# Reordered modulation sums in the front block, first-norm interleaving on the vector engine, one weight split moved off GpSimd, and output-weight and token load order in the middle block

A Trainium2 kernel in raw Bass, reviewed for correctness before it was run.

## The reference

~~~python
import jax, jax.numpy as jnp
from jax import lax
import numpy as np
D_MODEL = 1024
BATCH = 1
SEQ = 1024
DEPTH = 1
ATT_HEADS = 8
ATT_HEAD_DIM = 64
ATT_WIDTH = ATT_HEADS * ATT_HEAD_DIM
Q_BLOCK = 128
FORGET_BIAS_CENTER = 2.0
GM_GROUPS = 4
GM_GROUP_DIM = 128
GM_WIDTH = GM_GROUPS * GM_GROUP_DIM
GM_CHUNK = 128
PEER_HEADS = 8
PEER_KEY_DIM = 256
PEER_HALF = PEER_KEY_DIM // 2
N_KEYS = 128
N_EXPERTS = N_KEYS * N_KEYS
PEER_TOPK = 16
PEER_TOK_BLOCK = 128
IN_COLS = 3 * ATT_WIDTH + ATT_HEADS + 2 * GM_WIDTH + 2 * D_MODEL
SPLIT_POINTS = (ATT_WIDTH, 2 * ATT_WIDTH, 3 * ATT_WIDTH, 3 * ATT_WIDTH + ATT_HEADS,
                3 * ATT_WIDTH + ATT_HEADS + 2 * GM_WIDTH,
                3 * ATT_WIDTH + ATT_HEADS + 2 * GM_WIDTH + D_MODEL)
EPS = 1e-6
kernel_name = "fox_gmlp_peer_adaln_hybrid"
def rmsnorm(x, g):
    xf = x.astype(jnp.float32)
    y = xf * lax.rsqrt(jnp.mean(xf * xf, axis=-1, keepdims=True) + EPS)
    return (y * g.astype(jnp.float32)).astype(x.dtype)
def layernorm(x, g):
    xf = x.astype(jnp.float32)
    mu = jnp.mean(xf, axis=-1, keepdims=True)
    var = jnp.mean(jnp.square(xf - mu), axis=-1, keepdims=True)
    return ((xf - mu) * lax.rsqrt(var + EPS) * g.astype(jnp.float32)).astype(x.dtype)
def modulate(h, shift, scale):
    return h * (1.0 + scale[:, None, :]) + shift[:, None, :]
def fox_attention(q, k, v, log_f):
    B, S, H, Dh = q.shape
    nb = S // Q_BLOCK
    cum = jnp.cumsum(log_f.astype(jnp.float32), axis=1)
    cum_k = jnp.transpose(cum, (0, 2, 1))
    k_pos = jnp.arange(S)
    q_blocks = q.reshape(B, nb, Q_BLOCK, H, Dh).transpose(1, 0, 2, 3, 4)
    cq_blocks = cum_k.reshape(B, H, nb, Q_BLOCK).transpose(2, 0, 1, 3)
    starts = jnp.arange(nb) * Q_BLOCK
    scale = ATT_HEAD_DIM ** -0.5
    def one_block(args):
        q_blk, cq_blk, start = args
        s = jnp.einsum('bqhd,bkhd->bhqk', q_blk, k).astype(jnp.float32) * scale
        s = s + cq_blk[..., :, None] - cum_k[..., None, :]
        q_pos = start + jnp.arange(Q_BLOCK)
        causal = q_pos[:, None] >= k_pos[None, :]
        s = jnp.where(causal[None, None], s, -jnp.inf)
        p = jax.nn.softmax(s, axis=-1).astype(v.dtype)
        return jnp.einsum('bhqk,bkhd->bqhd', p, v)
    out = lax.map(one_block, (q_blocks, cq_blocks, starts))
    return out.transpose(1, 0, 2, 3, 4).reshape(B, S, H * Dh)
def gmlp_spatial_gating(z, ln_g, w_s, b_s):
    B, S, _ = z.shape
    u, v = jnp.split(z, 2, axis=-1)
    v = layernorm(v, ln_g)
    nc = S // GM_CHUNK
    v = v.reshape(B, nc, GM_CHUNK, GM_GROUPS, GM_GROUP_DIM)
    tril = jnp.tril(jnp.ones((GM_CHUNK, GM_CHUNK), dtype=bool))
    w = jnp.where(tril[None], w_s, jnp.zeros_like(w_s))
    mixed = jnp.einsum('gts,bcsgd->bctgd', w, v) + b_s.T[None, None, :, :, None]
    return u * mixed.reshape(B, S, GM_WIDTH)
def peer(h, w_query, sub_keys, expert_u, expert_v):
    B, S, D = h.shape
    n = B * S
    hf = h.reshape(n, D)
    q = (hf @ w_query).reshape(n, PEER_HEADS, 2, PEER_HALF)
    scores = jnp.einsum('nhpd,hpkd->nhpk', q, sub_keys).astype(jnp.float32)
    s_top, i_top = lax.top_k(scores, PEER_TOPK)
    cand_s = (s_top[:, :, 0, :, None] + s_top[:, :, 1, None, :]).reshape(n, PEER_HEADS, PEER_TOPK * PEER_TOPK)
    cand_i = (i_top[:, :, 0, :, None] * N_KEYS + i_top[:, :, 1, None, :]).reshape(n, PEER_HEADS, PEER_TOPK * PEER_TOPK)
    best_s, best_pos = lax.top_k(cand_s, PEER_TOPK)
    idx = jnp.take_along_axis(cand_i, best_pos, axis=-1)
    gates = jax.nn.softmax(best_s, axis=-1).astype(h.dtype)
    nblk = n // PEER_TOK_BLOCK
    def one_block(args):
        h_blk, idx_blk, g_blk = args
        u = jnp.take(expert_u, idx_blk, axis=0)
        act = jax.nn.gelu(jnp.einsum('thkd,td->thk', u, h_blk))
        vv = jnp.take(expert_v, idx_blk, axis=0)
        return jnp.einsum('thk,thkd->td', g_blk * act, vv)
    out = lax.map(one_block, (hf.reshape(nblk, PEER_TOK_BLOCK, D),
                              idx.reshape(nblk, PEER_TOK_BLOCK, PEER_HEADS, PEER_TOPK),
                              gates.reshape(nblk, PEER_TOK_BLOCK, PEER_HEADS, PEER_TOPK)))
    return out.reshape(B, S, D)
def setup_inputs(seed: int = 0) -> dict:
    key = jax.random.key(seed)
    ks = jax.random.split(key, 20)
    nrm = jax.random.normal
    L, D = DEPTH, D_MODEL
    return {
        "x": nrm(ks[0], (BATCH, SEQ, D), jnp.float32),
        "c": nrm(ks[1], (BATCH, D), jnp.float32),
        "w_mod": nrm(ks[2], (L, D, 6 * D), jnp.float32) * (0.5 * D ** -0.5),
        "b_mod": nrm(ks[3], (L, 6 * D), jnp.float32) * 0.02,
        "norm1_g": 1.0 + 0.05 * nrm(ks[4], (L, D), jnp.float32),
        "w_in": nrm(ks[5], (L, D, IN_COLS), jnp.float32) * D ** -0.5,
        "b_forget": FORGET_BIAS_CENTER + 0.5 * nrm(ks[6], (L, ATT_HEADS), jnp.float32),
        "ln_v_g": 1.0 + 0.05 * nrm(ks[7], (L, GM_WIDTH), jnp.float32),
        "w_spatial": nrm(ks[8], (L, GM_GROUPS, GM_CHUNK, GM_CHUNK), jnp.float32) * GM_CHUNK ** -0.5,
        "b_spatial": 1.0 + 0.1 * nrm(ks[9], (L, GM_GROUPS, GM_CHUNK), jnp.float32),
        "w_branch_a": nrm(ks[10], (L, ATT_WIDTH, D), jnp.float32) * ATT_WIDTH ** -0.5,
        "w_branch_b": nrm(ks[11], (L, GM_WIDTH, D), jnp.float32) * GM_WIDTH ** -0.5,
        "w_out": nrm(ks[12], (L, D, D), jnp.float32) * D ** -0.5,
        "norm2_g": 1.0 + 0.05 * nrm(ks[13], (L, D), jnp.float32),
        "w_query": nrm(ks[14], (L, D, PEER_HEADS * PEER_KEY_DIM), jnp.float32) * D ** -0.5,
        "sub_keys": nrm(ks[15], (L, PEER_HEADS, 2, N_KEYS, PEER_HALF), jnp.float32) * PEER_HALF ** -0.5,
        "expert_u": nrm(ks[16], (L, N_EXPERTS, D), jnp.float32) * D ** -0.5,
        "expert_v": nrm(ks[17], (L, N_EXPERTS, D), jnp.float32) * PEER_HEADS ** -0.5,
        "final_g": 1.0 + 0.05 * nrm(ks[18], (D,), jnp.float32),
    }
def reference(x, c, w_mod, b_mod, norm1_g, w_in, b_forget, ln_v_g, w_spatial, b_spatial,
              w_branch_a, w_branch_b, w_out, norm2_g, w_query, sub_keys, expert_u, expert_v,
              final_g):
    B, S, D = x.shape
    for l in range(DEPTH):
        mod = jax.nn.silu(c) @ w_mod[l] + b_mod[l]
        sh1, sc1, g1, sh2, sc2, g2 = jnp.split(mod, 6, axis=-1)
        h = modulate(rmsnorm(x, norm1_g[l]), sh1, sc1)
        proj = h @ w_in[l]
        q, k, v, f_logit, z, gate_a, gate_b = jnp.split(proj, SPLIT_POINTS, axis=-1)
        log_f = jax.nn.log_sigmoid(f_logit + b_forget[l])
        y_a = fox_attention(q.reshape(B, S, ATT_HEADS, ATT_HEAD_DIM),
                            k.reshape(B, S, ATT_HEADS, ATT_HEAD_DIM),
                            v.reshape(B, S, ATT_HEADS, ATT_HEAD_DIM), log_f)
        y_b = gmlp_spatial_gating(jax.nn.gelu(z), ln_v_g[l], w_spatial[l], b_spatial[l])
        merged = (jax.nn.sigmoid(gate_a) * (y_a @ w_branch_a[l])
                  + jax.nn.sigmoid(gate_b) * (y_b @ w_branch_b[l]))
        x = x + g1[:, None, :] * (merged @ w_out[l])
        h2 = modulate(rmsnorm(x, norm2_g[l]), sh2, sc2)
        x = x + g2[:, None, :] * peer(h2, w_query[l], sub_keys[l], expert_u[l], expert_v[l])
    return rmsnorm(x, final_g)
_drawn_inputs = setup_inputs
def setup_inputs(seed=0):
    import zlib
    import numpy as np
    out = dict(_drawn_inputs(seed))
    spreads = {}
    factors = {'b_mod': 3.358,
     'norm1_g': 4.522,
     'b_forget': 2.716,
     'ln_v_g': 8.0,
     'b_spatial': 4.318,
     'norm2_g': 14.066}
    for name, (base, spread) in spreads.items():
        noise = np.random.default_rng([zlib.crc32(name.encode()), seed]).standard_normal(out[name].shape)
        drawn = base * np.exp(spread * noise) if base else spread * noise
        out[name] = __import__('jax').numpy.asarray(drawn.astype(out[name].dtype))
    for name, factor in factors.items():
        out[name] = (out[name] * factor).astype(out[name].dtype)
    return out
~~~

## The kernel before

This version passed the check below.

Parts that the change does not touch are left out, as marked.

~~~python
from contextlib import ExitStack
import concourse.bass as bass
from concourse import mybir
F32 = mybir.dt.float32
F32R = mybir.dt.float32r
BF16 = mybir.dt.bfloat16
F16 = mybir.dt.float16
U32 = mybir.dt.uint32
ALU = mybir.AluOpType
ACT = mybir.ActivationFunctionType
AX = mybir.AxisListType
P = 128
D = 1024
SEQ = 1024
KD = D // P
TT = SEQ // P
HALF = 512
NH, DH = 8, 64
AW = NH * DH
GG, GD = 4, 128
GW = GG * GD
PH, TOPK, NKEYS = 8, 16, 128
PHALF = 128
NEXP = NKEYS * NKEYS
EPS = 1e-6
CW = 256
COL_K, COL_V, COL_F = AW, 2 * AW, 3 * AW
COL_U = 3 * AW + NH
COL_GV = COL_U + GW
COL_GATE = COL_U + 2 * GW
GATHERED = 3
DENSE = SEQ - GATHERED * P
HD = DENSE // 2
NEG = -1e30
LOWEST = -3.0e38
KB = 1024
BASE = 20992
RETRIEVE = "retrieve"
KEEP = 16512
class Core:
    def __init__(self, nc, ctx):
# ... lines 42 to 44 left out
        self.psum = ctx.enter_context(nc.psum_tensor("psum", [P, 8, HALF], F32))
        self.bank = [self.psum[:, n, :] for n in range(8)]
    def sem(self, name, lasting=False):
        stack, sems = {False: (self.early, self.early_sems), RETRIEVE: (self.second, self.second_sems)}.get(lasting, (None, None))
        s = (stack or self.ctx).enter_context(self.nc.semaphore(name))
# ... lines 50 to 76 left out
    def dram(self, name, shape, dt=F32):
        return self.nc.dram_tensor(name, shape, dt, kind="Internal").ap()
# ... lines 79 to 93 left out
class WeightRing:
# ... lines 95 to 110 left out
    def split_hi(self, nc, act, s, i, unit, parts=1):
        act.wait_ge(self.loaded[s], (i + 1) * 16 * parts)
        act.wait_ge(self.products, unit + 1)
        nc.scalar.activation(self.halves[s].hi[:], self.raw[s][:], ACT.Copy).then_inc(self.hi_done[s], 1)
    def split_lo(self, unit_of, eng, s, i, unit):
        eng.wait_ge(self.hi_done[s], i + 2)
        eng.wait_ge(self.products, unit + 1)
# ... lines 118 to 140 left out
def finish_mod(nc, dve, t, columns, a, b, g, first, end, scale, shift):
    cols = slice(first * KD, end * KD)
    nc.vector.tensor_tensor(t.mod[:, cols], columns, t.b_mod[:, cols], ALU.add)
    dve.drain()
    nc.vector.scalar_tensor_tensor(out=a[:], in0=t.mod[:, scale * KD:(scale + 1) * KD], scalar=1.0, in1=g,
                                   op0=ALU.add, op1=ALU.mult)
    nc.vector.tensor_copy(b[:], t.mod[:, shift * KD:(shift + 1) * KD])
    return dve.drain()
class Norm:
# ... lines 150 to 157 left out
    ACT_TILES, DVE_TILES = ((0, 1, 2), (4, 5)), ((3,), (6, 7))
# ... lines 159 to 183 left out
class Begin:
# ... lines 185 to 195 left out
    def turn(self, pe, n):
# ... lines 197 to 199 left out
        for k in range(4):
            last = self.nc.tensor.transpose(self.core.bank[2 + n % 2][:, k * P:(k + 1) * P], self.sk[:, 4 * n + k, :], self.t.ident[:])
        last.then_inc(self.sk_turned, 1)
    def query(self, pe, j):
# ... lines 204 to 211 left out
    def copy(self, act, n):
        act.wait_ge(self.sk_turned, n + 1)
        self.nc.scalar.activation(self.sk_t[:, 4 * n:4 * n + 4, :].rearrange("d a k -> d (a k)"), self.core.bank[2 + n % 2],
                                  ACT.Copy).then_inc(self.sc_copied, 1)
    def split_lo(self, dve):
        dve.sem_inc(self.ring.lo_done[0], 1)
        self.ring.split_lo(self.nc.vector, dve, 0, 0, 0)
class Middle:
    U = 8
    NC = D // CW
# ... lines 222 to 263 left out
    def load_gates(self, sp, c, b):
# ... lines 265 to 267 left out
        sp.dma_start(self.gate[b][:], self.gates[c * CW + b * P:c * CW + (b + 1) * P]).then_inc(self.gate_in[b], 16)
    def load_out(self, sp, c):
        if c < 2:
            sp.wait_ge(self.hi_done, c + 3)
            sp.wait_ge(self.lo_done, c + 3)
        else:
            sp.wait_ge(self.out_hi, c - 1)
            self.out_lo_ready(sp, c - 2)
        at = self.out_columns(c) * CW
        sp.dma_start(self.raw[c % 2][:], self.w_out[0, :, at:at + CW].rearrange("(k p) n -> p k n", p=P)).then_inc(
            self.out_loaded[c % 2], 16)
    def load_x(self, sp, tile):
        k = tile % 3
        if tile >= 3:
            sp.wait_ge(self.x2_stored[k], tile // 3 * 16)
            sp.wait_ge(self.xn_done, tile - 2)
        sp.dma_start(self.xs[k][:], self.x[tile * P:(tile + 1) * P, :]).then_inc(self.x_in[k], 16)
    def sync(self, sp):
        for c in range(1, self.NC):
            if c >= 2:
                self.load_merge(sp, c)
            for b in range(2):
                self.load_gates(sp, c, b)
        self.load_out(sp, 0)
        self.load_out(sp, 1)
        sp.wait_ge(self.products, self.U * self.NC)
        sp.dma_start(self.g1[:], self.t.gate_rows[0:1, :].to_broadcast([P, D])).then_inc(self.g_in, 16)
        for tile in range(3):
            self.load_x(sp, tile)
        self.load_out(sp, 2)
        self.load_out(sp, 3)
        sp.wait_ge(self.gate_used, 2 * 2 * self.NC)
        self.begin.sync(sp)
        for tile in range(TT):
            k = tile % 3
            sp.wait_ge(self.x2_done, tile + 1)
            sp.dma_start(self.x2_dram[tile * P:(tile + 1) * P, :], self.xs[k][:]).then_inc(self.x2_stored[k], 16)
            if 1 <= tile <= TT - 3:
                self.load_x(sp, tile + 2)
    def sync_end(self, sp):
        for k in range(3):
            sp.wait_ge(self.x2_stored[k], len(range(k, TT, 3)) * 16)
    def split_hi(self, act, c):
        act.wait_ge(self.loaded[c % 2], (c // 2 + 1) * 32)
        if c >= 2:
            act.wait_ge(self.products, self.U * (c - 1))
        k = slice(0, KD if c else 4)
        self.nc.scalar.activation(self.halves[c % 2].hi[:, k], self.raw[c % 2][:, k], ACT.Copy).then_inc(self.hi_done, 1)
    def split_first_hi(self, act, weighed, done):
        act.wait_ge(self.loaded[0], 32)
        act.wait_ge(weighed, done)
        self.nc.scalar.activation(self.first.hi[:], self.raw[0][:, 4:8], ACT.Copy).then_inc(self.first_split, 1)
# ... lines 320 to 323 left out
    def open_gate(self, act, c, b):
        act.wait_ge(self.gate_in[b], (c + 1) * 16)
        self.nc.scalar.activation(self.gate[b][:], self.gate[b][:], ACT.Sigmoid).then_inc(self.gate_open, 1)
    def split_lo(self, eng, unit_of, c):
        eng.wait_ge(self.hi_done, c + 1)
        if c >= 2:
# ... lines 330 to 401 left out
    def vector(self, dve):
# ... lines 403 to 414 left out
        def normed(tile):
# ... lines 416 to 423 left out
            nc.vector.tensor_scalar(self.xn[tile % 2][:], self.xs[tile % 3][:], self.rstd[:, at], None, ALU.mult).then_inc(self.xn_done, 1)
        def halve(tile):
            cols = slice(tile * P, (tile + 1) * P)
            dve.wait_ge(self.affine, tile + 1)
            split(nc, self.h2.hi[:, :, cols], self.h2.lo[:, :, cols], self.tmp[tile % 2][:]).then_inc(self.halved, 1)
        dve.wait_ge(self.g_in, 16)
        for tile in range(TT + 1):
            if tile < TT:
                add_up(tile)
            if tile >= 1 and tile != 1:
                halve(tile - 1)
            if tile < TT:
                normed(tile)
            if tile == 1:
                halve(0)
            if tile == 3:
                dve.drain()
                self.begin.split_lo(dve)
    def merge_ops(self, n):
        c, b, half, side = self.units[n]
# ... lines 444 to 467 left out
    def tensor(self, pe):
# ... lines 469 to 471 left out
        def turn(tile):
# ... lines 473 to 475 left out
            for k in range(KD):
                last = nc.tensor.transpose(self.core.bank[4 + 2 * (tile % 2) + k // 4][:, (k % 4) * P:(k % 4 + 1) * P],
                                           self.xn[tile % 2][:, k * P:(k + 1) * P], self.t.ident[:])
            last.then_inc(self.turned, 1)
        pe.wait_ge(self.gate_used, 2 * 2 * self.NC - 1)
# ... lines 481 to 513 left out
    def gpsimd(self, pool):
        for c in range(2, self.NC):
            self.split_lo(pool, self.nc.gpsimd, c)
        self.split_out_lo(pool, self.nc.gpsimd, 0)
def front(nc, core, t, x, c_in, b_mod, norm1_g, norm2_g, ln_v_g, b_forget, norm, ring, ring_g, w_in, w_mod, w_spatial, b_spatial,
          h, u_t, gv, v, yb_hi, yb_lo, y, middle, retrieve_ahead):
    staged = [core.at(f"pj_staged{k}", 160 + 2 * k, [P, HALF]) for k in range(4)]
    wm = [core.at(f"gm_wm{s}", 168 + 8 * s, [P, KD, CW]) for s in range(2)]
    column_sum = [core.at(f"gm_column_sum{s}", 184 + s, [P, CW]) for s in range(2)]
    tmp = [core.at(f"gm_tmp{k}", 186 + 2 * k, [P, 4, P]) for k in range(2)]
    ws, ws_t = core.at("gm_ws", 186, [P, GG, P]), core.at("gm_ws_t", 190, [P, GG, P])
    bs = core.at("gm_bs", 192, [P, GG, P])
    stats, mv = core.at("gm_stats", 194, [P, TT, 6]), core.at("gm_mv", 194.25, [P, TT, 2])
    root, rstd = core.at("gm_root", 194.375, [P, TT]), core.at("gm_rstd", 194.5, [P, TT])
    z, e = core.at("gm_z", 195, [P, SEQ]), core.at("gm_e", 199, [P, SEQ])
    rows8 = core.at("gm_rows8", 192, [KD, 2, P])
    ones = t.tri[:, P - 1:P]
    rows = core.at("pr_rows", 100, [P, P])
    pr_wm = [core.at(f"pr_wm{g}", kb, [P, KD, HALF]) for g, kb in enumerate((0, 32, 16, 48))]
    pr_sum = core.at("pr_sum", 101, [P, HALF + CW])
    pr_row = core.at("pr_row", 104, [1, HALF])
    wm_first = [core.at(f"gm_wm_first{s}", 80 + 8 * s, [P, KD, CW]) for s in range(2)]
    NSMALL = 4 * KD + 6 * KD + GG - KD
    R_B, R_1, R_2, R_L = KD, 7 * KD, 8 * KD, 9 * KD
    assert NSMALL == R_L + GG
    MOD_COLS = 2 * P
    rows_in, bf_in, consts, cols_ready = core.sem("pr_rows_in"), core.sem("pr_bf_in"), core.sem("pr_consts"), core.sem("pr_cols_ready")
    cols_done, silu_done, idsem, pr_multiplied, pr_summed, a_ready, row_product, row_done = (
        core.sem(f"pr_{n}") for n in ("cols_done", "silu_done", "id", "multiplied", "summed", "a_ready", "row_product", "row_done"))
    x_in, pr_wm_in = core.sems("pr_x_in", 2), core.sems("pr_wm_in", 4)
    norm_units = [(k, half) for part in range(2) for half in range(2) for k in range(part * KD // 2, (part + 1) * KD // 2)]
    staged_r = [core.at(f"pj_staged_r{k}", 160 + 2 * k, [P, HALF], F32R) for k in range(4)]
    stored, qk_hi = core.sems("pj_stored", 4, True), core.sem("pj_qk_hi")
    ws_in, bs_in, wm_in = core.sem("gm_ws_in"), core.sem("gm_bs_in"), core.sems("gm_wm_in", 2)
    turned, var_done, root_done, wt_done, vn_done, mixed, read = (
        core.sem(f"gm_{n}") for n in ("turned", "var_done", "root_done", "wt_done", "vn_done", "mixed", "read"))
    nz_done, ln_done, cum_done, decay_stored, gates_stored = (
        core.sem(f"gm_{n}") for n in ("nz_done", "ln_done", "cum_done", "decay_stored", "gates_stored"))
    multiplied, summed, gates_ready, gates_turned, rows_ready = (
        core.sem(f"gm_{n}") for n in ("multiplied", "summed", "gates_ready", "gates_turned", "rows_ready"))
    groups = [("u", COL_U, 2, 4), ("gv", COL_GV, 2, TT), ("f", COL_F, 1, 2), ("v", COL_V, 2, TT), ("qk", 0, 4, 4)]
    slots = [(kind, col + CW * c, c, per) for kind, col, n, per in groups for c in range(n)]
    first = [sum(slot[3] for slot in slots[:n]) for n in range(len(slots) + 1)]
    at_slot = {kind: [n for n, slot in enumerate(slots) if slot[0] == kind][-1] for kind, _, _, _ in groups}
    GV, F, V, LAST = at_slot["gv"], at_slot["f"], at_slot["v"], len(slots) - 1
    TILES = 4 * D // CW
# ... lines 560 to 563 left out
    QK, QK_USES, GATE_SLOTS = V + 1, 8, 2 * D // P
# ... lines 565 to 580 left out
    UNITS, PAIRS = NH * TT, NH * TT // 2
    AHEAD_GATES = 2
# ... lines 583 to 596 left out
    units = [(g, half) for g in range(GG) for half in range(2)]
    def free_at(n):
        return first[n - 1] + ring.FREE if n else 0
    with nc.Block() as block:
        @block.sync
        def _(sp):
# ... lines 603 to 617 left out
            def load_pieces(g):
                part, which = g // 2, g % 2
                col = which * D + part * HALF
                for kh in range(2):
                    n = 2 * g + kh
                    if n >= 4:
                        sp.wait_ge(pr_wm_in[n - 4], 16)
                    sp.dma_start(pr_wm[g][:, kh * 4:kh * 4 + 4, :], w_mod[0, kh * HALF:(kh + 1) * HALF, col:col + HALF].rearrange(
                        "(k p) n -> p k n", p=P)).then_inc(pr_wm_in[n % 4], 16)
            def load_tokens(half):
# ... lines 628 to 653 left out
            def load_gate(n):
                if n >= 1:
                    sp.wait_ge(ring_g.hi_done[(n - 1) % 2], (n - 1) // 2 + 2)
                    sp.wait_ge(ring_g.lo_done[(n - 1) % 2], (n - 1) // 2 + 2)
                col = COL_GATE + n * P
                sp.dma_start(ring_g.raw[n % 2][:], w_in[0, :, col:col + P].rearrange("(k p) n -> p k n", p=P)).then_inc(
                    ring_g.loaded[n % 2], 16)
            def load_head(hd):
# ... lines 662 to 706 left out
        def _(dve):
# ... lines 708 to 710 left out
            dve.wait_ge(consts, 3)
            nc.vector.tensor_copy(t.ident_bf[:], t.ident[:])
            dve.wait_ge(cols_ready, 1)
            nc.vector.tensor_copy(t.cols[:, 0:NSMALL], core.bank[0][:, 0:NSMALL])
            dve.drain().then_inc(cols_done, 1)
            nc.vector.tensor_copy(t.lnv[:], t.cols[:, R_L:NSMALL])
            dve.wait_ge(silu_done, 1)
            ring.split_lo(nc.vector, dve, 0, 0, 0)
            def mod_columns(g, ks):
                first_col, to = ((0, pr_sum[:, 0:HALF]), (CW, pr_sum[:, HALF:HALF + CW]))[g % 2]
                for k in ks:
                    if k % 4 == 0:
                        n = 2 * g + k // 4
                        dve.wait_ge(pr_wm_in[n % 4], 16 * (n // 4 + 1))
                    src = pr_wm[g][:, k, first_col:HALF]
                    if k == 0:
                        last = nc.vector.tensor_scalar(to, src, t.silu_c[:, 0:1], None, ALU.mult)
                    else:
                        dve.drain()
                        last = nc.vector.scalar_tensor_tensor(out=to, in0=src, scalar=t.silu_c[:, k:k + 1], in1=to,
                                                              op0=ALU.mult, op1=ALU.add)
                if ks[-1] == KD - 1:
                    last.then_inc(pr_multiplied, 1)
            def finish_part(part):
                ks = slice(part * KD // 2, (part + 1) * KD // 2)
                both = lambda v: v.rearrange("p (w k) -> p w k", w=2)
                dve.wait_ge(pr_summed, part + 1)
                nc.vector.tensor_tensor(both(t.mod[:, 0:2 * KD])[:, :, ks], both(core.bank[7][:, MOD_COLS:MOD_COLS + KD]),
                                        both(t.b_mod[:, 0:2 * KD])[:, :, ks], ALU.add)
                dve.drain()
                nc.vector.scalar_tensor_tensor(out=t.a1[:, ks], in0=both(t.mod[:, 0:2 * KD])[:, 1, ks], scalar=1.0, in1=t.norm1_g[:, ks],
                                               op0=ALU.add, op1=ALU.mult)
                nc.vector.tensor_copy(t.b1[:, ks], both(t.mod[:, 0:2 * KD])[:, 0, ks])
                dve.drain().then_inc(a_ready, 1)
            def halve(n):
                k, half = norm_units[n]
                to = slice(half * HALF, (half + 1) * HALF)
                dve.wait_ge(norm.affine, n + 1)
                if n < 4:
                    split(nc, h.hi[:, k, to], h.lo[:, k, to], norm.tmp[n % 4][:]).then_inc(norm.halved, 1)
                else:
                    nc.vector.tensor_tensor(h.lo[:, k, to], norm.tmp[n % 4][:], h.hi[:, k, to].bitcast(F32),
                                            ALU.subtract).then_inc(norm.halved, 1)
            mod_columns(0, range(KD))
            norm.invert(nc, dve, 0)
            mod_columns(1, range(4))
            norm.scale_by_vector(nc, dve, 0)
            mod_columns(1, range(4, KD))
            finish_part(0)
            for n in range(4):
                halve(n)
            mod_columns(2, range(4))
            norm.invert(nc, dve, 1)
            norm.scale_by_vector(nc, dve, 1)
            mod_columns(2, range(4, KD))
            for n in range(4):
                halve(4 + n)
                mod_columns(3, range(2 * n, 2 * n + 2))
            finish_part(1)
            for n in range(8, 16):
                halve(n)
            def mod_tile(m):
                dve.wait_ge(wm_in[m % 2], (m // 2 + 1) * 16)
                if m >= 2:
                    dve.wait_ge(summed, m - 1)
                to, src = column_sum[m % 2][:], wm_first[m] if m < 2 else wm[m % 2]
                nc.vector.tensor_scalar(to, src[:, 0, :], t.silu_c[:, 0:1], None, ALU.mult)
                for k in range(1, KD):
                    dve.drain()
                    last = nc.vector.scalar_tensor_tensor(out=to, in0=src[:, k, :], scalar=t.silu_c[:, k:k + 1], in1=to,
                                                          op0=ALU.mult, op1=ALU.add)
                last.then_inc(multiplied, 1)
            def variances():
                dve.wait_ge(ring.evicted, first[GV + 1] + ring.FREE)
                for c in range(TT):
                    nc.vector.bn_stats(stats[:, c, :], gv[:, c, :])
                dve.drain()
                for c in range(TT):
                    nc.vector.bn_aggr(mv[:, c, :], stats[:, c, :])
                dve.drain()
# ... lines 791 to 804 left out
            def decays():
# ... lines 806 to 808 left out
                dve.drain()
                nc.vector.tensor_tensor_scan(e[0:NH, :], ones[0:NH, :].to_broadcast([NH, SEQ]), z[0:NH, :], 0.0,
                                             ALU.mult, ALU.add)
                dve.drain()
# ... lines 813 to 836 left out
            for n in range(len(slots)):
                if n >= 2:
                    ring.split_lo(nc.vector, dve, n % 2, n // 2, free_at(n))
                if n == GV + 2:
                    variances()
# ... lines 842 to 854 left out
            def split_gate(n):
                if n == 0:
                    dve.wait_ge(ring.products, ring.produced(first[LAST] - 1))
                ring_g.split_lo(nc.vector, dve, n % 2, n // 2, 2 * n - 1 if n >= 2 else 0)
            split_gate(0)
            for k in (6, 7):
# ... lines 861 to 940 left out
            middle.weigh(dve, 0)
            middle.split_lo(dve, nc.vector, 0)
            fold(PAIRS - 2)
            lower_y(2)
# ... lines 945 to 949 left out
            middle.weigh(dve, 2)
            middle.weigh(dve, 3)
            middle.split_lo(dve, nc.vector, 1)
            middle.vector(dve)
        @block.tensor
        def _(pe):
            pe.sem_inc(ring.products, ring.FREE + 1)
            pe.sem_inc(ring_g.products, ring_g.FREE + 1)
            pe.wait_ge(rows_in, 5 * 16)
            pe.wait_ge(consts, 3)
            nc.tensor.transpose(core.bank[0][:, 0:NSMALL], rows[0:NSMALL, :], t.ident[0:NSMALL, 0:NSMALL]).then_inc(cols_ready, 1)
            pe.wait_ge(silu_done, 1)
            def row_products(g, kh):
                n = 2 * g + kh
                pe.wait_ge(pr_wm_in[n % 4], 16 * (n // 4 + 1))
                for k in range(kh * 4, kh * 4 + 4):
                    last = nc.tensor.matmul(core.bank[7][0:1, 0:CW], t.silu_c[:, k:k + 1], pr_wm[g][:, k, 0:CW],
                                            start=k == 0, stop=k == KD - 1)
                if kh == 1:
                    last.then_inc(row_product, 1)
            def mod_sums(part):
                to = core.bank[7][:, MOD_COLS:MOD_COLS + KD]
                pe.wait_ge(row_done, part + 1)
                for b in range(2):
                    at = part * CW + b * P
                    nc.tensor.transpose(to[:, 4 + b:5 + b], pr_row[0:1, at:at + P], t.ident[0:1, 0:1])
                pe.wait_ge(pr_multiplied, 2 * part + 2)
                for b, col in enumerate((0, 1, 2, 3, 6, 7)):
                    last = nc.tensor.matmul(to[:, col:col + 1], pr_sum[:, b * P:(b + 1) * P], ones, start=True, stop=True)
                last.then_inc(pr_summed, 1)
            def turn(n):
                k, half = norm_units[n]
                norm.scaled(pe, half)
                if n >= 3:
                    pe.wait_ge(norm.affine, n - 2)
                for tt in range(4):
                    last = nc.tensor.transpose(core.bank[4 + n % 3][:, tt * P:(tt + 1) * P],
                                               norm.xn[:, half * 4 + tt, k * P:(k + 1) * P], t.ident[:])
                last.then_inc(norm.turned, 1)
            def first_slot(n):
                k, half = norm_units[n]
                tokens = slice(half * HALF, (half + 1) * HALF)
                if k == 0:
                    pe.wait_ge(ring.evicted, 2 * half + 2)
                pe.wait_ge(norm.halved, n + 1)
                for nb in range(2):
                    for i, (w, v) in enumerate(passes(ring.halves[0], h)):
                        last = nc.tensor.matmul(core.bank[2 * half + nb], w[:, k, nb * P:(nb + 1) * P], v[:, k, tokens],
                                                start=k == 0 and i == 0, stop=k == KD - 1 and i == 2)
                    if k == KD - 1:
                        last.then_inc(ring.products, 1)
            row_products(1, 0)
            row_products(1, 1)
            turn(0)
            turn(1)
            mod_sums(0)
            turn(2)
            ring.ready(pe, 0, 0)
            for n in range(4):
                if n == 0:
                    turn(3)
                first_slot(n)
            row_products(3, 0)
            for n in (4, 5, 6):
                turn(n)
            row_products(3, 1)
            turn(7)
            for n in (4, 5, 6):
                first_slot(n)
                turn(n + 4)
            mod_sums(1)
            first_slot(7)
            for n in range(8, 16):
                if n + 3 < 16:
                    turn(n + 3)
                first_slot(n)
            def column_sums(m):
                pe.wait_ge(multiplied, m + 1)
                for b in range(CW // P):
                    at = m * CW // P + b
                    last = nc.tensor.matmul(core.bank[7][:, at:at + 1], column_sum[m % 2][:, b * P:(b + 1) * P], ones,
                                            start=True, stop=True)
                last.then_inc(summed, 1)
            def mix(n):
                g, half = units[n]
                if n >= 3:
                    pe.wait_ge(read, n - 2)
                for c in range(4):
                    last = nc.tensor.matmul(core.bank[4 + n % 3][:, c * P:(c + 1) * P],
                                            gv[:, half * 4 + c, g * GD:(g + 1) * GD], ws_t[:, g, :], start=True, stop=True)
                last.then_inc(mixed, 1)
            for n, (kind, col, c, per) in enumerate(slots):
                if n == 0:
                    continue
# ... lines 1044 to 1055 left out
                if n == 1:
                    pe.wait_ge(ws_in, 16)
                    for g in range(GG):
                        last = nc.tensor.transpose(core.bank[4][:, g * P:(g + 1) * P], ws[:, g, :], t.ident[:])
                    last.then_inc(turned, 1)
                for m in sums_after[n]:
# ... lines 1062 to 1098 left out
            def turn_weights(m, r):
# ... lines 1100 to 1109 left out
                for at, u, kt in blocks:
                    last = nc.tensor.transpose(core.bank[4 + c % 2][:, at * P:(at + 1) * P],
                                               prob[u % 4][:, kt * P:(kt + 1) * P], t.ident[:])
                last.then_inc(turned_p, 1)
            def weigh(m, r):
# ... lines 1115 to 1133 left out
            for g, part in enumerate((2, 5)):
                last = nc.tensor.transpose(core.bank[4][0:KD, g * P:(g + 1) * P],
                                           t.mod[:, part * KD:(part + 1) * KD], t.ident[:])
            last.then_inc(gates_turned, 1)
            gate(pe, gate_ops(0))
# ... lines 1139 to 1141 left out
            FILL = {4: (3, 3, 3, 3, 3, 3, 3, 3), 3: (4, 4, 4, 4, 4, 4), 2: (6, 6, 6, 6), 1: (10, 14)}
# ... lines 1143 to 1174 left out
        def _(act):
# ... lines 1176 to 1182 left out
            nc.scalar.activation(t.silu_c[:], t.cols[:, 0:KD], ACT.Silu).then_inc(silu_done, 1)
            nc.scalar.activation(norm.root[:, 0:1], ones, ACT.Sqrt)
            ring.split_hi(nc, act, 0, 0, 0)
            def squares(n):
# ... lines 1187 to 1189 left out
            def copy_row(part):
                act.wait_ge(row_product, part + 1)
                nc.scalar.activation(pr_row[0:1, part * CW:(part + 1) * CW], core.bank[7][0:1, 0:CW], ACT.Copy)
                act.drain().then_inc(row_done, 1)
            def affine(n):
# ... lines 1195 to 1223 left out
            affine(7)
            ring.split_hi(nc, act, 1, 0, free_at(1))
            act.wait_ge(a_ready, 2)
            for n in range(8, 16):
                affine(n)
            act.wait_ge(bf_in, 16)
            for n, (kind, col, c, per) in enumerate(slots):
                if 0 < n < LAST:
                    ring.split_hi(nc, act, (n + 1) % 2, (n + 1) // 2, free_at(n + 1))
                elif n == LAST:
                    act.wait_ge(ring.products, ring.produced(first[LAST] - 1))
# ... lines 1235 to 1340 left out
            copy_rest(PAIRS - 1)
            for n in range(5, 8):
                raise_y(n)
            middle.open_gate(act, 0, 1)
            middle.split_hi(act, 1)
            middle.scalar(act)
        @block.gpsimd
        def _(pool):
            nc.gpsimd.memset(t.ident[:], 0.0).then_inc(idsem, 1)
            nc.gpsimd.memset(t.mask[:], 0.0).then_inc(idsem, 1)
            nc.gpsimd.memset(t.tri[:], 1.0).then_inc(idsem, 1)
            nc.gpsimd.iota(t.iota16[:], pattern=[[1, TOPK]], base=0, channel_multiplier=0,
                           allow_small_or_imprecise_dtypes=True)
            pool.wait_ge(idsem, 3)
            nc.gpsimd.affine_select(out=t.ident[:], in_=t.ident[:], compare_op=ALU.not_equal, fill=1.0, base=0,
                                    pattern=[[-1, P]], channel_multiplier=1).then_inc(consts, 1)
            nc.gpsimd.affine_select(out=t.mask[:], in_=t.mask[:], compare_op=ALU.is_ge, fill=NEG, base=0,
                                    pattern=[[-1, P]], channel_multiplier=1).then_inc(consts, 1)
            nc.gpsimd.affine_select(out=t.tri[:], in_=t.tri[:], compare_op=ALU.is_ge, fill=0.0, base=0,
                                    pattern=[[1, P]], channel_multiplier=-1).then_inc(consts, 1)
            ring.split_lo(nc.gpsimd, pool, 1, 0, free_at(1))
            for use in range(2 * QK_USES):
                c, j = use // 4, use % 4
                rows_at = slice(c * CW + (j % 2) * P, c * CW + (j % 2 + 1) * P)
                pool.wait_ge(qk_hi, use + 1)
                pool.dma_start(t.qk_dram[0, rows_at, (j // 2) * HALF:(j // 2 + 1) * HALF], staged_r[use % 2][:].bitcast(F32)).then_inc(stored[use % 2], 16)
                pool.wait_ge(ring.evicted, first[QK + c] + j + 1 + ring.FREE)
                pool.dma_start(t.qk_dram[1, rows_at, (j // 2) * HALF:(j // 2 + 1) * HALF],
                               staged_r[2 + use % 2][:].bitcast(F32)).then_inc(stored[2 + use % 2], 16)
            for r in range(2 * GATE_SLOTS):
                pool.wait_ge(ring_g.evicted, r + 1 + ring_g.FREE)
                pool.dma_start(t.gate_dram[(r // 2) * P:(r // 2 + 1) * P, (r % 2) * HALF:(r % 2 + 1) * HALF],
                               staged[r % 2][:]).then_inc(stored[r % 2], 16)
            middle.gpsimd(pool)
class Ahead:
    FIRST, IN_HEADS, IN_TAIL = 2, 6, 3
    HEADS = IN_HEADS + IN_TAIL
    EVERY = NKEYS // 8
    EXTRA = 5
    BLOCKS = EVERY + EXTRA
    def __init__(self, nc, core, t, expert_u, expert_u_t, h):
# ... lines 1382 to 1423 left out
    def turn(self, pe, n, m, pair):
        pe.wait_ge(self.un_in[m], pair * 16 + 16)
        for q in range(2):
            pe.wait_ge(self.lo_out, (n - self.HEADS) * 2 + (q + 1))
            for k in range(4):
                kb = 4 * q + k
                last = self.nc.tensor.matmul(self.turn_bank[q][:, k * P:(k + 1) * P], self.un[m][:, kb * P:(kb + 1) * P], self.t.ident[:],
                                             start=k == 0, stop=k == 3, is_transpose=True, skip_group_check=True)
            last.then_inc(self.turned, 1)
# ... lines 1433 to 1471 left out
def retrieve(nc, core, t, ring, begin, w_query, h, pick_i, pick_j, gate, ahead, h_rows):
# ... lines 1473 to 1476 left out
    NSUM, ROUND = TOPK + 7 * 8 + 8, 1.5 * 2.0 ** 23
# ... lines 1478 to 1492 left out
    HB = P // 2
# ... lines 1494 to 1498 left out
    U = 4
    JOBS, FIRST_JOB = ahead.IN_HEADS, ahead.FIRST
    with nc.Block() as block:
# ... lines 1502 to 1521 left out
        def _(pool):
            pool.sem_inc(ring.lo_done[1], 1)
            ring.split_lo(nc.gpsimd, pool, 1, 0, U)
            def decode(h, s):
                pl, (a, b) = place[:].rearrange("p t k -> p (t k)"), (ab[s][:, 0, :], ab[s][:, 1, :])
# ... lines 1527 to 1553 left out
                if h + 3 < PH:
                    ring.split_lo(nc.gpsimd, pool, (h + 3) % 2, (h + 3) // 2, (h + 3) * U)
                ahead.lower_columns(pool, nc.gpsimd, h + 1, (h + 1) % 2)
                for p in range(2):
                    hot4 = hot[p].rearrange("p (t k) a -> p t k a", t=TT)
                    pool.wait_ge(hot_done, h * 2 + (p + 1))
                    nc.gpsimd.tensor_tensor(hot4, hot4, top_f[s][:, :, p, :].unsqueeze(2).to_broadcast([P, TT, TOPK, TOPK]),
                                            ALU.mult).then_inc(picked, 1)
            ring.split_lo(nc.gpsimd, pool, 0, 1, 2 * U)
            ahead.lower_columns(pool, nc.gpsimd, 0, 0)
            for d in range(PH - 1):
# ... lines 1565 to 1568 left out
        def _(pe):
# ... lines 1570 to 1596 left out
            def rows_by_token(n):
# ... lines 1598 to 1602 left out
                for k in range(4):
                    for a, part in enumerate((h.lo, h.hi)):
                        last = nc.tensor.matmul(core.bank[4 + n % 2][:, k * P:(k + 1) * P],
                                                part[:, k0 + k, tile * P:(tile + 1) * P].bitcast(F32), t.ident[:], start=a == 0, stop=a == 1)
                last.then_inc(h_turned, 1)
            for k in range(ahead.IN_TAIL):
# ... lines 1609 to 1614 left out
        def _(act):
# ... lines 1616 to 1662 left out
            chunk(0)
            nc.scalar.activation(t.minus[:], t.ident[:], ACT.Copy, scale=-1.0)
            chunk(1)
            for h in range(PH - 2):
# ... lines 1667 to 1683 left out
        def _(dve):
# ... lines 1685 to 1784 left out
            LAST = PH - 1
# ... lines 1786 to 1796 left out
class Scatter:
    G = 16
    def __init__(self, nc, core, t, ahead):
        self.nc, self.core, self.t, self.ahead = nc, core, t, ahead
        G, B = self.G, t.WB
# ... lines 1802 to 1816 left out
    GATE_SCALE = 2.0 ** 15
    def prepare(self, pick_i, pick_j, gate, g_row, g_gate):
# ... lines 1819 to 1821 left out
        with nc.Block() as block:
# ... lines 1823 to 1829 left out
            def _(pe):
                for a, src in enumerate((pick_i, pick_j, gate)):
                    for half in range(2):
                        for k in range(4):
                            last = nc.tensor.transpose(core.bank[2 * a + half][:, k * P:(k + 1) * P], src[:, half * 4 + k, :], t.ident[:])
                    last.then_inc(turned, 1)
            @block.scalar
# ... lines 1837 to 1948 left out
def experts(nc, core, t, expert_u, expert_u_t, expert_v, h, h_rows, acc, g_row, g_gate, ahead, scatter, end):
    PRIME = 24
    NSTEP = NKEYS // 2
    NB = DENSE // t.WB
    NKEPT = 4
    KEPT = NKEPT // 2
    NU = DENSE // P - KEPT
    PERIOD = 4
    PER = 4 * PERIOD - 2
    ROWS = 2 * GATHERED
    SLOTS = 2 * ROWS
# ... lines 1960 to 1969 left out
    FIRST_TURN = scatter.GROUPS - scatter.NG
    FIRST_PARTS = ((1, 2), (3, 4), (5, 6, 7), (8, 9), (10, 11), (12, 13), (14, 15, 16), (17, 18), (19, 20), (21, 22), (23, 24, 25), (26, 27))
    PEELED = len(FIRST_PARTS) // PERIOD
# ... lines 1973 to 1987 left out
    LATE = NSTEP // PERIOD - 1 - ahead.EXTRA
    LATE_BEFORE = {2: 8, 3: 12, 4: 14, 5: 18, 6: 20}
# ... lines 1990 to 2017 left out
    ORDER = (("share", 0), ("kept", 0), ("share", 1), ("kept", 1), ("share", 2))
# ... lines 2019 to 2043 left out
    NI = NSTEP // PERIOD - 1
    ALL_HIDDEN = NI * PER - 2 * ahead.EXTRA + PER + PRIME
# ... lines 2046 to 2049 left out
    with nc.Block() as block:
# ... lines 2051 to 2084 left out
        def _(pool):
            u_all, v_all = expert_u[0], expert_v[0]
            def gather(all_rows, to, s, col, done):
                nc.gpsimd.indirect_dma_start(to[:], None, all_rows, bass.IndirectOffsetOnAxis(row[s][:, col:col + 1], 0)).then_inc(done, 16)
            def refill(c, s, slot, all_rows, to, col, done):
                pool.wait_ge(row_used, c * SLOTS + slot)
                if slot == 1:
                    pool.wait_ge(indexed, c + 2)
                pool.sem_inc(carried, 1)
                gather(all_rows, to[col % 3], s, col, done[col % 3])
            def rows(c, s, last=False):
                for k in range(3):
# ... lines 2097 to 2116 left out
        def _(pe):
# ... lines 2118 to 2182 left out
            LATEST = {0: ("hide", 2, -1), 1: ("share", -1, 1), 2: ("share", -1, 2), 3: ("share", -1, 2)}
# ... lines 2184 to 2462 left out
class Finish:
    ORDER = (5, 6, 7, 2, 3, 4, 0, 1)
    LOADS = (0, 2, 3, 5, 6, 8)
    ADDS = {2: (0,), 3: (1,), 4: (2,)}
# ... lines 2467 to 2530 left out
def decoder_layer(nc, x, c, w_mod, b_mod, norm1_g, w_in, b_forget, ln_v_g, w_spatial, b_spatial, w_branch_a, w_branch_b,
          w_out, norm2_g, w_query, sub_keys, expert_u, expert_v, final_g, expert_u_t, out):
    with ExitStack() as ctx:
        core = Core(nc, ctx)
        t = core
        t.ident, t.ident_bf = core.keep("ident", [P, P]), core.keep("ident_bf", [P, P], BF16)
        t.mask, t.tri = core.keep("mask", [P, P], BF16), core.keep("tri", [P, P])
        t.minus = core.keep("minus", [P, P], F32R)
# ... lines 2539 to 2541 left out
        t.lnv = core.keep("lnv", [P, GG])
        t.silu_c, t.mod = core.keep("silu_c", [P, KD]), core.keep("mod", [P, 6 * KD])
        t.b_mod, t.norm1_g, t.norm2_g = t.cols[:, KD:7 * KD], t.cols[:, 7 * KD:8 * KD], t.cols[:, 8 * KD:9 * KD]
        t.gate_rows = core.dram("gate_rows", [2, D])
# ... lines 2546 to 2585 left out
_INS = ["x", "c", "w_mod", "b_mod", "norm1_g", "w_in", "b_forget", "ln_v_g", "w_spatial", "b_spatial", "w_branch_a",
        "w_branch_b", "w_out", "norm2_g", "w_query", "sub_keys", "expert_u", "expert_v", "final_g"]
def kernel(**inputs):
# ... lines 2589 to 2593 left out
    for name in _INS:
        a = np.ascontiguousarray(inputs[name])
        arrays[f"in_{name}"] = a
        args[name] = nc.dram_tensor(f"in_{name}", a.shape, mybir.dt.from_np(a.dtype), kind="ExternalInput").ap()
    columns = np.asarray(inputs["expert_u"])[0].reshape(NKEYS // 2, 2, NKEYS, KD, P).transpose(0, 4, 1, 3, 2)
    arrays["in_expert_u_t"] = np.ascontiguousarray(columns).reshape(NKEYS // 2, P, 2, D)
    args["expert_u_t"] = nc.dram_tensor("in_expert_u_t", (NKEYS // 2, P, 2, D), F32, kind="ExternalInput").ap()
    out = nc.dram_tensor("out_dram", (1, SEQ, D), F32, kind="ExternalOutput").ap()
# ... lines 2602 to 2605 left out
~~~

## The change

The change shortens the critical path to the first modulated activations. The modulation column sums are broken into shift sums, a row turn and scale sums, so TensorE can issue each as soon as its operand is ready. The first part's sums go to bank 3, so they do not share a bank with the open row-product group in bank 7. VectorE interleaves its halving work with the second part's column products more finely and takes over the low split of weight slot 1 from GpSimd. In the middle block the third and fourth `w_out` loads are issued earlier relative to the token loads.

~~~diff
--- before.py
+++ after.py
@@ -289,14 +289,15 @@
             for b in range(2):
                 self.load_gates(sp, c, b)
         self.load_out(sp, 0)
         self.load_out(sp, 1)
+        self.load_out(sp, 2)
         sp.wait_ge(self.products, self.U * self.NC)
         sp.dma_start(self.g1[:], self.t.gate_rows[0:1, :].to_broadcast([P, D])).then_inc(self.g_in, 16)
-        for tile in range(3):
-            self.load_x(sp, tile)
-        self.load_out(sp, 2)
+        self.load_x(sp, 0)
         self.load_out(sp, 3)
+        self.load_x(sp, 1)
+        self.load_x(sp, 2)
         sp.wait_ge(self.gate_used, 2 * 2 * self.NC)
         self.begin.sync(sp)
         for tile in range(TT):
             k = tile % 3
@@ -535,9 +536,10 @@
     wm_first = [core.at(f"gm_wm_first{s}", 80 + 8 * s, [P, KD, CW]) for s in range(2)]
     NSMALL = 4 * KD + 6 * KD + GG - KD
     R_B, R_1, R_2, R_L = KD, 7 * KD, 8 * KD, 9 * KD
     assert NSMALL == R_L + GG
-    MOD_COLS = 2 * P
+    def mod_at(part):
+        return (core.bank[3][:, 0:KD], core.bank[7][:, CW:CW + KD])[part]
     rows_in, bf_in, consts, cols_ready = core.sem("pr_rows_in"), core.sem("pr_bf_in"), core.sem("pr_consts"), core.sem("pr_cols_ready")
     cols_done, silu_done, idsem, pr_multiplied, pr_summed, a_ready, row_product, row_done = (
         core.sem(f"pr_{n}") for n in ("cols_done", "silu_done", "id", "multiplied", "summed", "a_ready", "row_product", "row_done"))
     x_in, pr_wm_in = core.sems("pr_x_in", 2), core.sems("pr_wm_in", 4)
@@ -734,9 +736,9 @@
             def finish_part(part):
                 ks = slice(part * KD // 2, (part + 1) * KD // 2)
                 both = lambda v: v.rearrange("p (w k) -> p w k", w=2)
                 dve.wait_ge(pr_summed, part + 1)
-                nc.vector.tensor_tensor(both(t.mod[:, 0:2 * KD])[:, :, ks], both(core.bank[7][:, MOD_COLS:MOD_COLS + KD]),
+                nc.vector.tensor_tensor(both(t.mod[:, 0:2 * KD])[:, :, ks], both(mod_at(part)),
                                         both(t.b_mod[:, 0:2 * KD])[:, :, ks], ALU.add)
                 dve.drain()
                 nc.vector.scalar_tensor_tensor(out=t.a1[:, ks], in0=both(t.mod[:, 0:2 * KD])[:, 1, ks], scalar=1.0, in1=t.norm1_g[:, ks],
                                                op0=ALU.add, op1=ALU.mult)
@@ -756,19 +758,30 @@
             mod_columns(1, range(4))
             norm.scale_by_vector(nc, dve, 0)
             mod_columns(1, range(4, KD))
             finish_part(0)
-            for n in range(4):
-                halve(n)
-            mod_columns(2, range(4))
+            halve(0)
+            halve(1)
+            mod_columns(2, range(0, 1))
+            halve(2)
+            mod_columns(2, range(1, 2))
+            halve(3)
+            mod_columns(2, range(2, 3))
             norm.invert(nc, dve, 1)
             norm.scale_by_vector(nc, dve, 1)
-            mod_columns(2, range(4, KD))
-            for n in range(4):
-                halve(4 + n)
-                mod_columns(3, range(2 * n, 2 * n + 2))
+            mod_columns(2, range(3, KD))
+            halve(4)
+            mod_columns(3, range(0, 3))
+            halve(5)
+            mod_columns(3, range(3, 6))
+            halve(6)
+            mod_columns(3, range(6, KD))
+            halve(7)
             finish_part(1)
-            for n in range(8, 16):
+            for n in range(8, 12):
+                halve(n)
+            ring.split_lo(nc.vector, dve, 1, 0, free_at(1))
+            for n in range(12, 16):
                 halve(n)
             def mod_tile(m):
                 dve.wait_ge(wm_in[m % 2], (m // 2 + 1) * 16)
                 if m >= 2:
@@ -966,17 +979,21 @@
                     last = nc.tensor.matmul(core.bank[7][0:1, 0:CW], t.silu_c[:, k:k + 1], pr_wm[g][:, k, 0:CW],
                                             start=k == 0, stop=k == KD - 1)
                 if kh == 1:
                     last.then_inc(row_product, 1)
-            def mod_sums(part):
-                to = core.bank[7][:, MOD_COLS:MOD_COLS + KD]
+            def shift_sums(part):
+                pe.wait_ge(pr_multiplied, 2 * part + 1)
+                for b in range(4):
+                    nc.tensor.matmul(mod_at(part)[:, b:b + 1], pr_sum[:, b * P:(b + 1) * P], ones, start=True, stop=True)
+            def turn_row(part):
                 pe.wait_ge(row_done, part + 1)
                 for b in range(2):
                     at = part * CW + b * P
-                    nc.tensor.transpose(to[:, 4 + b:5 + b], pr_row[0:1, at:at + P], t.ident[0:1, 0:1])
+                    nc.tensor.transpose(mod_at(part)[:, 4 + b:5 + b], pr_row[0:1, at:at + P], t.ident[0:1, 0:1])
+            def scale_sums(part):
                 pe.wait_ge(pr_multiplied, 2 * part + 2)
-                for b, col in enumerate((0, 1, 2, 3, 6, 7)):
-                    last = nc.tensor.matmul(to[:, col:col + 1], pr_sum[:, b * P:(b + 1) * P], ones, start=True, stop=True)
+                for b in range(2):
+                    last = nc.tensor.matmul(mod_at(part)[:, 6 + b:7 + b], pr_sum[:, HALF + b * P:HALF + (b + 1) * P], ones, start=True, stop=True)
                 last.then_inc(pr_summed, 1)
             def turn(n):
                 k, half = norm_units[n]
                 norm.scaled(pe, half)
@@ -998,12 +1015,14 @@
                                                 start=k == 0 and i == 0, stop=k == KD - 1 and i == 2)
                     if k == KD - 1:
                         last.then_inc(ring.products, 1)
             row_products(1, 0)
+            shift_sums(0)
             row_products(1, 1)
             turn(0)
+            turn_row(0)
+            scale_sums(0)
             turn(1)
-            mod_sums(0)
             turn(2)
             ring.ready(pe, 0, 0)
             for n in range(4):
                 if n == 0:
@@ -1015,10 +1034,13 @@
             row_products(3, 1)
             turn(7)
             for n in (4, 5, 6):
                 first_slot(n)
+                if n == 5:
+                    turn_row(1)
+                    shift_sums(1)
                 turn(n + 4)
-            mod_sums(1)
+            scale_sums(1)
             first_slot(7)
             for n in range(8, 16):
                 if n + 3 < 16:
                     turn(n + 3)
@@ -1357,9 +1379,8 @@
             nc.gpsimd.affine_select(out=t.mask[:], in_=t.mask[:], compare_op=ALU.is_ge, fill=NEG, base=0,
                                     pattern=[[-1, P]], channel_multiplier=1).then_inc(consts, 1)
             nc.gpsimd.affine_select(out=t.tri[:], in_=t.tri[:], compare_op=ALU.is_ge, fill=0.0, base=0,
                                     pattern=[[1, P]], channel_multiplier=-1).then_inc(consts, 1)
-            ring.split_lo(nc.gpsimd, pool, 1, 0, free_at(1))
             for use in range(2 * QK_USES):
                 c, j = use // 4, use % 4
                 rows_at = slice(c * CW + (j % 2) * P, c * CW + (j % 2 + 1) * P)
                 pool.wait_ge(qk_hi, use + 1)
~~~

## The check

The check is the build for the chip, then a run in the instruction-level simulator with its race detector on. The run must end, and the outputs must be finite and agree with the reference within bounds. The ways it can end:

A. it passes
B. a data race: two accesses to the same memory (SBUF, PSUM or DRAM) that nothing orders, a PSUM bank conflict among them
C. a semaphore race: a wait that different increments can meet, or an increment or clear that is not ordered with a wait and can change what the wait sees
D. deadlock or hang: instructions wait on each other for ever, whether the build finds the cycle, the simulator stops, or the run times out
E. NaN or inf turns up in an output or on the way
F. wrong values: finite, but they differ from the reference by more than the check allows
G. a read of memory that was never written or still holds another tile's data, or an access out of bounds
H. the build refuses the kernel: no space, an operand or instruction that the hardware rules do not allow, or a check of the builder such as low-precision accumulation
I. the chip stops the program with an error

## The review, before the run

**Bank 3 as `mod_at(0)` (least trusted).**
- TensorE writes columns 0–3 in `shift_sums(0)`, 4–5 in `turn_row(0)` and 6–7 in `scale_sums(0)`. All eight columns are written before `last.then_inc(pr_summed, 1)`.
- VectorE reads them after `dve.wait_ge(pr_summed, part + 1)`.
- The next TensorE writer is `first_slot(4)` (half 1, nb 1, bank 3). It waits `norm.halved` ≥ 5, and `halve(4)` follows `finish_part(0)` and its drain in VectorE order.
- Visible users of other banks in this window are `turn` (4–6), `first_slot(0..3)` (0–1), the small columns (0) and the row products (7).
- The bodies of `squares` and of several `Norm` methods are left out. A scratch output to bank 3 there would race.

**Accumulation groups.**
- `row_products(1, 0)` leaves a group open in bank 7 until `row_products(1, 1)`. The Trainium skill's PSUM page says a start clears the written bits of the whole bank over the written quadrants.
- `shift_sums(0)` runs inside that window, but in bank 3, so the group survives.
- In part 1, `turn_row(1)` and `shift_sums(1)` use bank 7 only after `row_products(3, 1)` has closed and `row_done` ≥ 2 shows that ScalarE has copied the row.

**`pr_multiplied` counts.**
- Only piece calls ending at k = 7 increment: `range(KD)`, `range(4, KD)`, `range(3, KD)` and `range(6, KD)`, giving 1, 2, 3, 4.
- The waits are 1 and 2 for part 0, then 3 and 4 for part 1.
- Each resumed piece drains before it accumulates. The DMA waits at k = 0 and k = 4 still fall inside the ranges.

**`pr_sum` reuse.**
- Piece 2 overwrites columns 0–511 after `pr_summed` ≥ 1. That comes from a later TensorE instruction than `shift_sums(0)`, so the earlier reads are complete.
- Shift sums read 0–511 while VectorE writes 512–767, so the ranges are disjoint.
- The column mapping (0–3, 4–5, 6–7) equals the old tuple `(0, 1, 2, 3, 6, 7)` plus the row turn.

**Deadlock in the front block.**
- `shift_sums(0)` now delays `row_product` until piece 0 is multiplied. From ScalarE, VectorE needs only `silu_done` and the slot 0 high split for that, and ScalarE issues both before the row copy.
- `turn_row(1)` sits before `turn(9)`. ScalarE's second row copy must precede its `a_ready` ≥ 2 wait, and so needs only turns up to 7, which are already issued.
- `scale_sums(1)` needs piece 3, which finishes after `halve(6)`. Of the halvings, TensorE needs only `halved` ≥ 7 to get there. `halve(7)` does not wait on `pr_summed`, so there is no cycle.

**Slot 1 low split on VectorE.**
- It waits `hi_done[1]` ≥ 2. ScalarE issues that split after `affine(7)`, and `halve(11)` has already required `affine` ≥ 12.
- Its `products` wait is FREE + 1, which is the initial increment.
- Increments to `lo_done[1]` keep their number, and later splits are on the same engine. The removed GpSimd code made no initial increment.
- GpSimd's next stores wait on `qk_hi`, so they did not depend on the removed split.

**Middle loads.**
- `load_out(2)` overwrites `raw[0]` only after `out_hi` ≥ 1 and `out_lo_ready(sp, 0)`, the guards it had before. `load_out(0)` already wrote `raw[0]` before the products wait, so the region is free.
- `g1` and every `load_x` still follow `sp.wait_ge(self.products, self.U * self.NC)`.
- `load_out(3)` now precedes `load_x(1)` and `load_x(2)`. Its splits of chunks 0 and 1 should not need those tokens, since tile 0's output needs all four weight chunks. The bodies of `split_out_hi` and `split_out_lo` are hidden, which leaves a small deadlock risk.

**Numerics and build.** The arithmetic and operand shapes are unchanged, and the subtraction already runs on VectorE for other slots.

Chances: A 78%, B 9%, C 2%, D 5%, E 1%, F 2%, G 1%, H 1%, I 1%.

Forecast: A

## The result

The version passed the check. It also gave the right result on a Trainium2 chip.

## An earlier try

An earlier version of this change failed with a data race:

~~~text
PsumBankConflict: PSUM bank conflict (core 0): Activation READ(psum) and the earlier PE WRITE(psum) both use PSUM bank 7, partitions 0-31, and nothing orders them: the earlier instruction is PE instruction #85 and engine Activation is only synchronized with PE instructions through #77. Two engines may not access one 2048-byte PSUM bank within the same 32-partition quadrant at the same time, reads included and whether or not their bytes overlap (here partitions 0-127 on PE and 0-0 on Activation): the bank is one single-ported RAM per partition and the hardware does not arbitrate. On trn2 the NEFF runs to completion and NRT reports TRAINIUM_NC_ERROR_TYPE_PSUM_COLLISION (NRT_EXEC_COMPLETED_WITH_ERR, code 1004), a colliding read can return corrupted data and a colliding Activation or DVE write is mostly dropped; measured for every pairing of a PE write, an Activation read or write and a DVE read or write in one block, clean across quadrants and across banks. Order the two with a semaphore wait, or put them on different banks. (neuron-cc's scheduler fences such pairs, in a pass concourse does not run; Tile serializes the accesses to each PSUM bank.)
[cut]
~~~

From that version to this one:

~~~diff
--- before.py
+++ after.py
@@ -978,23 +978,24 @@
                 for k in range(kh * 4, kh * 4 + 4):
                     last = nc.tensor.matmul(core.bank[7][0:1, 0:CW], t.silu_c[:, k:k + 1], pr_wm[g][:, k, 0:CW],
                                             start=k == 0, stop=k == KD - 1)
                 if kh == 1:
                     last.then_inc(row_product, 1)
             def shift_sums(part):
                 pe.wait_ge(pr_multiplied, 2 * part + 1)
                 for b in range(4):
                     nc.tensor.matmul(mod_at(part)[:, b:b + 1], pr_sum[:, b * P:(b + 1) * P], ones, start=True, stop=True)
-            def scale_sums(part):
+            def turn_row(part):
                 pe.wait_ge(row_done, part + 1)
                 for b in range(2):
                     at = part * CW + b * P
                     nc.tensor.transpose(mod_at(part)[:, 4 + b:5 + b], pr_row[0:1, at:at + P], t.ident[0:1, 0:1])
+            def scale_sums(part):
                 pe.wait_ge(pr_multiplied, 2 * part + 2)
                 for b in range(2):
                     last = nc.tensor.matmul(mod_at(part)[:, 6 + b:7 + b], pr_sum[:, HALF + b * P:HALF + (b + 1) * P], ones, start=True, stop=True)
                 last.then_inc(pr_summed, 1)
             def turn(n):
                 k, half = norm_units[n]
                 norm.scaled(pe, half)
                 if n >= 3:
                     pe.wait_ge(norm.affine, n - 2)
@@ -1012,34 +1013,37 @@
                     for i, (w, v) in enumerate(passes(ring.halves[0], h)):
                         last = nc.tensor.matmul(core.bank[2 * half + nb], w[:, k, nb * P:(nb + 1) * P], v[:, k, tokens],
                                                 start=k == 0 and i == 0, stop=k == KD - 1 and i == 2)
                     if k == KD - 1:
                         last.then_inc(ring.products, 1)
             row_products(1, 0)
             shift_sums(0)
             row_products(1, 1)
             turn(0)
+            turn_row(0)
             scale_sums(0)
             turn(1)
             turn(2)
             ring.ready(pe, 0, 0)
             for n in range(4):
                 if n == 0:
                     turn(3)
                 first_slot(n)
             row_products(3, 0)
             for n in (4, 5, 6):
                 turn(n)
             row_products(3, 1)
             turn(7)
-            shift_sums(1)
             for n in (4, 5, 6):
                 first_slot(n)
+                if n == 5:
+                    turn_row(1)
+                    shift_sums(1)
                 turn(n + 4)
             scale_sums(1)
             first_slot(7)
             for n in range(8, 16):
                 if n + 3 < 16:
                     turn(n + 3)
                 first_slot(n)
             def column_sums(m):
                 pe.wait_ge(multiplied, m + 1)
~~~

## Which parts matter

Each of these was run through the same check:

- the change without its part at lines 293 to 299 (from `sp.wait_ge(self.products, self.U * self.NC)`) of the kernel before: passed the check

## Why

**Bank 7, part 1: the ScalarE row copy against the shift sums.** `row_products(3, 1)` puts a row in `core.bank[7][0:1, 0:CW]`, and ScalarE reads it in `copy_row`. `mod_at(1)` is `core.bank[7][:, CW:CW + KD]`: other columns, but the same bank and quadrant.

What orders them is `turn_row(1)`, which begins with `pe.wait_ge(row_done, part + 1)`. ScalarE raises `row_done` with `act.drain().then_inc(row_done, 1)` after its copy. `shift_sums(1)` stands directly after `turn_row(1)` in TensorE order, so it inherits that wait.

The earlier try shows the slip. There `shift_sums(1)` stood after `turn(7)` and waited only on `pr_multiplied`. That semaphore comes from VectorE and says nothing about ScalarE's copy. The tool reported a ScalarE read of bank 7 on partitions 0-0 against a TensorE write on 0-127. The row products write one partition, and the row transposes wait for `row_done`, so the shift sums are the write that fits. The repair split the turn from the scale sums and put it, with its wait, ahead of the shift sums, which moved behind `first_slot(5)`.

**Bank 3, part 0.** `shift_sums(0)` runs between the two halves of an open accumulation group: `row_products(1, 0)` starts it with `start=k == 0`, and `row_products(1, 1)` finishes it. The Trainium skill's PSUM page says a starting matmul clears the written bits of its whole bank over the quadrants it writes. With part 0 still in bank 7, the product for k = 4 would overwrite the sum of k = 0 to 3, giving wrong values with no error on the chip (not run). `mod_at(0)` is in bank 3, so the group keeps its bits.

VectorE reads bank 3 after `dve.wait_ge(pr_summed, part + 1)`. The next visible TensorE writer is `first_slot(4)`, which waits for `norm.halved` 5, and `halve(4)` follows `finish_part(0)` on VectorE.

**Order on TensorE.** `scale_sums(1)` stands before `first_slot(7)` and the loop whose first trip calls `turn(11)`. Its wait for `pr_multiplied` 4 needs `halve(6)`, and so turns already issued. Had it been placed after `turn(11)`, TensorE would stand at `norm.affine` 9. ScalarE would stand at `act.wait_ge(a_ready, 2)` before `affine(8)`, and VectorE at `pr_summed` 2 in `finish_part(1)`. That increment would lie behind TensorE's own wait (not run).

**Counts.** `pr_multiplied` rises only when a piece reaches `KD - 1`, so the four pieces give 1 to 4 and match the four waits. VectorE rewrites `pr_sum` for piece 2 only after `pr_summed` 1, which TensorE raises after every part-0 read.

**Weight slot 1.** The low split now follows `halve(11)` on VectorE. By then `affine(8)` to `affine(11)` have run, which ScalarE places after `ring.split_hi(nc, act, 1, 0, free_at(1))`. Neither of the split's printed waits, on `hi_done` and `products`, therefore needs anything later.

**Loads.** `load_out(2)` keeps its own guards, `self.out_hi` and `out_lo_ready`. `g1` and every `load_x` remain behind the products wait. The run without this reordering also passed, so the front-block changes do not depend on it.

**Not settled.** The bodies of `squares`, the `Norm` methods and the output splits are left out. That they do not clash rests on the passing runs alone. No run varied the part 0 bank choice or the moved split on its own.

## On a chip

This version also gave the right result on a Trainium2 chip, so the simulator's pass was borne out there once. The Trainium skill's PSUM page says a colliding read near the edge of the overlap can return wrong data without an error, so one good chip run would not by itself prove bank ordering; the race detector's pass carries that.

## The review in hindsight

The forecast was right. The step that decided it is the line that part 1's sums "use bank 7 only after `row_products(3, 1)` has closed and `row_done` ≥ 2 shows that ScalarE has copied the row". That is exactly the ordering the earlier try lacked. The check of the open group in bank 7 against `shift_sums(0)` in bank 3 was also sound.

What remains is a matter of emphasis. Least trust went to bank 3 because of the bodies left out, though all visible accesses there are chained by `pr_summed` and `norm.halved`. The earlier try broke in bank 7, where `shift_sums` has no wait of its own for the ScalarE copy. In this version it is ordered because `turn_row(1)` stands in front of it. The review gave the fact without saying that it rests on call order.

## What to carry to other kernels

When one group of matmuls is split into pieces that can move, list for each piece which wait it now stands behind; a wait that used to cover the whole group may cover only one piece. Check every PSUM reader and writer on another engine by bank and quadrant rather than by column, since disjoint columns of one bank still conflict within a quadrant. Before placing a starting matmul between two halves of an accumulation group, make sure it goes to another bank, or at least to quadrants that the group does not use.
